# A change to a kernel

A Trainium2 kernel in raw Bass. Each change is traced through the code before it is run; then its result is given, and at the end why.

## The inputs

From the reference program:

~~~python
D_MODEL = 1024
BATCH = 1
SEQ = 512
DEPTH = 1
DEC_BATCH = 1
DEC_SEQ = 64
PAST_LEN = 1024
CHUNK = 64
Q_BLOCK = 128
HEAD_DIM = 64
GW = D_MODEL // 4
GROUP_HEADS = GW // HEAD_DIM
D_MIX = 4 * GW
CONV_WIDTH = 31
GDN_CONV_WIDTH = 4
RWKV_W_LORA = 16
RWKV_A_LORA = 16
RWKV_G_LORA = 32
N_EXPERT_GROUPS = 4
EXPERTS_PER_GROUP = 4
N_EXPERTS = N_EXPERT_GROUPS * EXPERTS_PER_GROUP
TOP_K_IN_GROUP = 2
D_EXPERT = 256
DN_ALPHA = (2 * DEPTH) ** 0.25
DN_BETA = (8 * DEPTH) ** -0.25
LN_EPS = 1e-5
GN_EPS = 64e-5
F32 = jnp.float32
CONV_COLS = 2 * GW
GDN_COLS = 4 * GW + 2 * GROUP_HEADS
RWKV_COLS = 3 * GW + RWKV_W_LORA + RWKV_A_LORA + RWKV_G_LORA
FOX_COLS = 3 * GW + GROUP_HEADS
N_IN = CONV_COLS + GDN_COLS + RWKV_COLS + FOX_COLS
kernel_name = 'hymba_conformer_gdn_rwkv7_fox_hmoe_step'
~~~

The reference program's inputs, by name, type and shape:

~~~text
x_prompt: float32 [1, 512, 1024]
x_sample: float32 [1, 64, 1024]
cache_fox_k: float32 [1, 1, 1024, 4, 64]
cache_fox_v: float32 [1, 1, 1024, 4, 64]
cache_fox_logf: float32 [1, 1, 1024, 4]
state_conv: float32 [1, 1, 30, 256]
state_gdn_conv: float32 [1, 1, 3, 768]
state_gdn: float32 [1, 1, 4, 64, 64]
state_rwkv_shift: float32 [1, 1, 832]
state_rwkv: float32 [1, 1, 4, 64, 64]
w_in: float32 [1, 1024, 3148]
conv_w: float32 [1, 31, 256]
conv_b: float32 [1, 256]
conv_ln_g: float32 [1, 256]
conv_ln_b: float32 [1, 256]
gdn_conv_w: float32 [1, 4, 768]
gdn_a_log: float32 [1, 4]
gdn_dt_bias: float32 [1, 4]
gdn_norm_w: float32 [1, 64]
rwkv_mu: float32 [1, 832]
rwkv_w0: float32 [1, 256]
rwkv_w_up: float32 [1, 16, 256]
rwkv_a0: float32 [1, 256]
rwkv_a_up: float32 [1, 16, 256]
rwkv_g_up: float32 [1, 32, 256]
rwkv_k_k: float32 [1, 256]
rwkv_k_a: float32 [1, 256]
rwkv_r_k: float32 [1, 4, 64]
rwkv_lnx_g: float32 [1, 256]
rwkv_lnx_b: float32 [1, 256]
fox_b_f: float32 [1, 4]
w_out: float32 [1, 1024, 1024]
ln1_g: float32 [1, 1024]
ln1_b: float32 [1, 1024]
router_g_w: float32 [1, 1024, 4]
router_g_b: float32 [1, 4]
router_e_w: float32 [1, 1024, 16]
router_e_b: float32 [1, 16]
exp_w_gate: float32 [1, 16, 1024, 256]
exp_w_up: float32 [1, 16, 1024, 256]
exp_w_down: float32 [1, 16, 256, 1024]
ln2_g: float32 [1, 1024]
ln2_b: float32 [1, 1024]
~~~

## The kernel

This version passes the check below. Parts that the changes do not touch are left out, as marked.

~~~python
from contextlib import ExitStack
import numpy as np
import concourse.bass as bass
from concourse import mybir
F32 = mybir.dt.float32
ALU = mybir.AluOpType
ACT = mybir.ActivationFunctionType
AX = mybir.AxisListType.X
P = 128
D = 1024
KD = D // P
TP, TS = 512, 64
T = TP + TS
HALF = T // 2
HEADS, HD = 4, 64
GW = HEADS * HD
CHUNK = 64
PAST = 1024
CW = 31
CPAD = CW - 1
GTAPS = 4
PAD = GTAPS - 1
HW = 2 * PAD + T
SCOL = 2 * PAD + TP
TILES = [(0, 128), (128, 128), (256, 128), (384, 128), (512, 64)]
PIECES = [(0, TP, PAD), (TP, TS, SCOL)]
NT = len(TILES)
EXPERTS, FF = 16, 256
CAP = 128
FAR = 1e6
GROUPS = 4
DECAY = float(np.exp(-0.5))
ALPHA = 2.0 ** 0.25
LN_EPS, GN_EPS, RMS_EPS, L2_EPS = 1e-5, 64e-5, 1e-6, 1e-6
NEG = -1e30
SMALL, VAL, GATE, BQ, BK, BV, BZ, CR, CK, CV, DQ, DK, DV = 0, 1, 3, 5, 7, 9, 11, 13, 15, 17, 19, 21, 23
NCH = 25
RING = 4
ROWS = slice(96, 108)
TOP, LOW = slice(64, 128), slice(0, 64)
CONST = ["ident", "strict_l", "strict_u", "incl_u", "neg_strict_l", "neg_incl_u", "first_l", "first_u",
         "join2", "join4", "join8", "join16", "join32", "neg_causal", "head_ones", "mean_ones", "shift0", "shift1"]
SEL_G, SEL_F, SEL_PAIR, NSEL = 0, 4, 8, 10
PARAMS = [("conv_w", 2 * CW), ("conv_b", 2), ("conv_g", 2), ("conv_lb", 2), ("gconv_w", 6 * GTAPS),
          ("gnorm", 1), ("mu", 6), ("mu_s", 1), ("w0", 2), ("a0", 2), ("k_k", 2), ("k_a", 2), ("r_k", 2),
          ("lnx_g", 2), ("lnx_b", 2), ("row_bias", 1), ("row_alog", 1), ("row_sign", 1)]
PCOL, NPC = {}, 0
# ... lines 48 to 50 left out
STAGES = {
# ... lines 52 to 59 left out
AFTER = {n: i + 1 for v in STAGES.values() for i, n in enumerate(v.split())}
def own_order(engine, own):
    count = {}
    def mark(instruction, sem=None):
        sem = own if sem is None else sem
        count[sem.name] = count.get(sem.name, 0) + 1
        instruction.then_inc(sem, 1)
    def o(instruction, sem=None):
        mark(instruction, sem)
        sem = own if sem is None else sem
        engine.wait_ge(sem, count[sem.name])
    return o, mark
def step_kernel(nc, a):
    ctx = ExitStack()
    with ctx:
        def sb(name, words):
            return ctx.enter_context(nc.sbuf_tensor(name, [P, words], F32))
        def sem(name):
            return ctx.enter_context(nc.semaphore(name))
        def carve(region, at, *shape):
            n = int(np.prod(shape))
            v = region[:, at:at + n]
            if len(shape) > 1:
                names = "abcd"[:len(shape)]
                v = v.rearrange(f"p ({' '.join(names)}) -> p {' '.join(names)}",
                                **dict(zip(names[1:], shape[1:])))
            assert at + n <= region.shape[1], (region.name, at + n)
            return v, at + n
        def carve_all(region, at, *shapes):
            out = []
            for shape in shapes:
                v, at = carve(region, at, *shape)
                out.append(v)
            return out + [at]
# ... lines 94 to 98 left out
        mixT, _ = carve(rM, 0, 8, T)
        consts, _ = carve(sb("consts", len(CONST) * P), 0, len(CONST), P)
        sel, _ = carve(sb("sel", NSEL * P), 0, NSEL, P)
# ... lines 102 to 105 left out
        ps = ctx.enter_context(nc.psum_tensor("ps", [P, 8, 512], F32))
        def C(name):
            return consts[:, CONST.index(name), :]
        def pp(name, i=0, rows=slice(0, P)):
            at = PCOL[name] + i
            return par[rows, at:at + 1]
        ident = C("ident")
        hb, _ = carve(rH, 0, NCH, HW)
# ... lines 114 to 122 left out
        (rowz, rowt, Fp, Fs, uat) = carve_all(rU, uat0, [T], [T], [TP], [PAST + TS])
        fcache, _ = carve(rM, 4 * T, PAST)
        (kcT, vc, sc0, sc1, pT, vtok, _) = carve_all(
            rX, 0, [2, PAST], [8, GW], [PAST + TS], [PAST + TS], [2, T], [NT, GW])
        sc = [sc0, sc1]
        stat = sb("stat", 64)
        mx, rs = stat[:, 0:2], stat[:, 2:4]
        ealog = stat[:, 4:5]
        (cu, cacc, csig, csq, crs, gacc, _) = carve_all(
            rU, uat, [2, 2 * CPAD + T], [2, CPAD + T], [2, HW], [2, T], [T], [6, PAD + T])
        ccen = csig[:, :, 0:T]
        (gsig, _) = carve_all(rU, uat, [6, PAD + T])
        (gsq, _) = carve(rU, uat, 4, T)
# ... lines 136 to 142 left out
        U = []
# ... lines 144 to 148 left out
        IS, _ = carve(rU, uat + 7 * T, 5, 4, HD)
# ... lines 150 to 158 left out
        slots_x = nc.dram_tensor("slots_x", (EXPERTS * CAP, D), F32, kind="Internal").ap()
        slots_y = nc.dram_tensor("slots_y", (EXPERTS * CAP, D), F32, kind="Internal").ap()
# ... lines 161 to 164 left out
        hs = hg[:, 0, 0:FF]
# ... lines 166 to 171 left out
        idx = ctx.enter_context(nc.sbuf_tensor("slot_index", [P, 2 * NT + 1], mybir.dt.int32))
# ... lines 173 to 182 left out
        S = {n: sem(n) for n in names}
# ... lines 184 to 190 left out
        HEADP = [(h // 2, (h % 2) * HD) for h in range(HEADS)]
        mixer_bank = [0, 4]
        JOINS = ["join2", "join4", "join8", "join16", "join32"]
        def tile_cols(i):
            return PAD + TILES[i][0] if i < 4 else SCOL
        def bank4(b, n, rows=None):
            return ps[0:(rows or n), b, 0:4 * n].rearrange("p (h t) -> p h t", h=4)
        def par_pair(v):
            return v.rearrange("p (pair par) t -> p par pair t", par=2)
        def two_banks(b, n):
            return ps[:, b:b + 2, 0:n]
        def halves(v):
            return v.rearrange("p (u t) -> p u t", u=2)
        def chunks(v):
            return v.rearrange("p c (k t) -> p c k t", t=CHUNK)
        def bcast(v, shape):
            return v.to_broadcast(shape) if not isinstance(v, (int, float)) else v
        def bc_mid(v, k):
            return v.rearrange("p (o t) -> p o t", o=1).to_broadcast([v.shape[0], k, v.shape[1]])
        block = ctx.enter_context(nc.Block())
        @block.sync
        def _(sp):
            sp.dma_start(xT, a["xT"]).then_inc(S["ld_x"], 16)
            for j in range(NCH):
                if j >= RING:
                    sp.wait_ge(S["proj_done"], j - RING + 1)
# ... lines 217 to 221 left out
                if j == BZ + RING:
                    sp.wait_ge(S["evac"], BZ)
                    sp.wait_ge(S["ld_pad"], 16)
                    for k, end in enumerate((PAD + TP, HW)):
                        sp.dma_start(a["o_gconv"][:, k], hb[:, BQ:BQ + 6, end - PAD:end]).then_inc(S["st_gconv"], 16)
            sp.wait_ge(S["shift_rows"], 1)
            sp.dma_start(a["o_shift"], lasts).then_inc(S["st_hb"], 16)
            sp.wait_ge(S["evac"], NCH)
            for t0, n, c0 in PIECES:
                sp.dma_start(a["o_kv"][:, :, t0:t0 + n], hb[:, DK:DK + 4, c0:c0 + n]).then_inc(S["st_hb"], 16)
            sp.wait_ge(S["vec_stage"], AFTER["rows_done"])
            sp.dma_start(a["o_logf"], rowy[104:108, :]).then_inc(S["st_rows"], 16)
            sp.wait_ge(S["u_S"], 18)
# ... lines 235 to 248 left out
            def gate_up(e, loaded):
                sp.dma_start(wgu[e % 2], a["w_gu"][e]).then_inc(loaded[e % 2], 16)
            def down(e, loaded):
                sp.dma_start(wdn[e % 2], a["w_dn"][e]).then_inc(loaded[e % 2], 16)
            def block_rows(e):
                sp.dma_start(xb[e % 2], slots_x[e * CAP:(e + 1) * CAP]).then_inc(ld_xb[e % 2], 16)
# ... lines 255 to 292 left out
        def _(pool):
            o, mark = own_order(pool, S["pool_step"])
            o(nc.gpsimd.memset(zero_rows, 0.0), S["rows_zero"])
            nc.gpsimd.memset(hb[:, :, 0:PAD], 0.0).then_inc(S["pads_zero"], 1)
            nc.gpsimd.memset(Fp, 0.0)
            nc.gpsimd.memset(Fs, 0.0)
            nc.gpsimd.memset(toks, 0.0).then_inc(S["zeros_set"], 1)
            pool.wait_ge(S["proj_done"], NCH)
            pool.dma_start(slots_x.rearrange("(e p) d -> p e d", p=P),
                           zero_rows.rearrange("p (o d) -> p o d", o=1).to_broadcast([P, EXPERTS, D])).then_inc(S["slots_zero"], 16)
            pool.wait_ge(S["o_act"], 20)
            pool.wait_ge(S["vec_stage"], AFTER["w_mix"])
            pool.wait_ge(S["st_hb"], 48)
            pool.wait_ge(S["vec_stage"], AFTER["w_prep"])
            for u in U:
                nc.gpsimd.memset(u["BA"], 0.0)
                o(nc.gpsimd.memset(u["IS"], 0.0))
                for c in range(5):
                    for h in range(HEADS):
                        nc.gpsimd.affine_select(out=u["IS"][LOW, c, h], in_=u["IS"][LOW, c, h],
                                                compare_op=ALU.not_equal, fill=1.0, base=0,
                                                pattern=[[-1, HD]], channel_multiplier=1)
            nc.gpsimd.memset(KA, 0.0).then_inc(S["u_mask"], 1)
            for i, (t0, n) in enumerate(TILES):
                for m, u in enumerate(U):
                    k = 2 * i + m + 1
                    pool.wait_ge(S["u_N"], k)
                    d = u["N"][0:n, :, 0:n]
                    nc.gpsimd.affine_select(out=d, in_=d, compare_op=ALU.not_equal, fill=1.0, base=0,
                                            pattern=[[0, 4], [-1, n]], channel_multiplier=1).then_inc(S["u_diag"], 1)
                for m, u in enumerate(U):
                    k = 2 * i + m + 1
                    pool.wait_ge(S["u_diag"], k)
                    nc.gpsimd.tensor_tensor(u["ED"][0:n, 1, :, 0:n], u["N"][0:n, :, 0:n],
                                            bc_mid(C("first_l")[0:n, 0:n], 4), ALU.mult).then_inc(S["u_D0"], 1)
            pool.wait_ge(S["vec_stage"], AFTER["r_slots"])
            pool.wait_ge(S["slots_zero"], 16)
            for i, (t0, n) in enumerate(TILES):
                for k in range(2):
                    c = k * NT + i
                    pool.indirect_dma_start(slots_x[:, :], bass.IndirectOffsetOnAxis(idx[0:n, c:c + 1], 0), x1[0:n, i], None,
                                            bounds_check=EXPERTS * CAP - 1, oob_is_err=False).then_inc(S["r_scat"], 16)
            pool.wait_ge(S["x_dn"], EXPERTS)
            for k in range(2):
                pool.wait_ge(st_yb[k], 8 * EXPERTS)
            for i, (t0, n) in enumerate(TILES):
                for k in range(2):
                    c = k * NT + i
                    pool.indirect_dma_start(got[0:n, i, k], None, slots_y[:, :], bass.IndirectOffsetOnAxis(idx[0:n, c:c + 1], 0),
                                            bounds_check=EXPERTS * CAP - 1, oob_is_err=False).then_inc(ld_got[i], 16)
        @block.scalar
        def _(act):
            o, mark = own_order(act, S["act_step"])
            A = nc.scalar.activation
# ... lines 347 to 349 left out
            act.dma_start(fcache[ROWS, :], a["f_cache"]).then_inc(S["ld_fcache"], 16)
            act.dma_start(consts, a["consts"]).then_inc(S["ld_const"], 16)
            act.dma_start(sel, a["sel"]).then_inc(S["ld_const"], 16)
            act.dma_start(hb[:, :, SCOL - PAD:SCOL], a["pads"]).then_inc(S["ld_pad"], 16)
            act.dma_start(cu[:, :, CPAD + TP:2 * CPAD + TP], a["conv_state"]).then_inc(S["ld_state"], 16)
            def rows_log():
                act.wait_ge(S["vec_stage"], AFTER["rows_neg"])
                act.wait_ge(S["ld_param"], 48)
                o(A(rowt[ROWS, :], rowt[ROWS, :], ACT.Exp))
                A(ealog[ROWS, :], pp("row_alog", 0, ROWS), ACT.Exp)
                A(rowt[ROWS, :], rowt[ROWS, :], ACT.Ln, bias=1.0).then_inc(S["act_stage"], 1)
            def conv_gate():
                act.wait_ge(S["evac"], GATE + 2)
                act.wait_ge(S["ld_pad"], 16)
                act.wait_ge(S["pads_zero"], 1)
                A(csig, hb[:, GATE:GATE + 2, :], ACT.Sigmoid).then_inc(S["act_stage"], 1)
                act.wait_ge(S["pe_stage"], AFTER["g_decp"])
                A(decG[TOP], ps[TOP, 4, 0:36].rearrange("p (h c) -> p h c", c=9), ACT.Exp).then_inc(S["act_stage"], 1)
            def gdn_per_token():
                act.wait_ge(S["vec_stage"], AFTER["g_tok"])
                A(beta, toks[:, :, 0, 4:8], ACT.Exp)
                A(nbeg, tG, ACT.Exp)
                A(eGL, toks[:, :, 2, 0:4], ACT.Exp).then_inc(S["act_stage"], 1)
            def four_banks(v):
                return v.rearrange("p c (u t) -> p (c u) t", u=2)
            def gdn_decay():
                act.wait_ge(S["pe_stage"], AFTER["g_pairs"])
                A(four_banks(gR), ps[:, 4:8, 0:HALF], ACT.Exp).then_inc(S["act_stage"], 1)
            def conv_square():
                act.wait_ge(S["vec_stage"], AFTER["c_cen"])
                A(csq, ccen, ACT.Square).then_inc(S["act_stage"], 1)
            def conv_norm():
                act.wait_ge(S["pe_stage"], AFTER["c_var"])
                o(A(halves(crs), two_banks(6, HALF), ACT.Ln, bias=LN_EPS))
                A(crs, crs, ACT.Exp, scale=-0.5).then_inc(S["act_stage"], 1)
                act.wait_ge(S["vec_stage"], AFTER["c_lin"])
                A(csq, ccen, ACT.Sigmoid).then_inc(S["act_stage"], 1)
            def gdn_sigmoid():
                act.wait_ge(S["st_conv"], 32)
                act.wait_ge(S["vec_stage"], AFTER["c_done"])
                A(gsig, gacc, ACT.Sigmoid).then_inc(S["act_stage"], 1)
            def gdn_square():
                act.wait_ge(S["vec_stage"], AFTER["g_silu"])
                A(gsq, rG[:, 0:4 * T].rearrange("p (c t) -> p c t", c=4), ACT.Square).then_inc(S["act_stage"], 1)
                A(gz, hb[:, BZ:BZ + 2, :], ACT.Sigmoid).then_inc(S["act_stage"], 1)
            def gdn_rsqrt(c, stage):
                act.wait_ge(S["pe_stage"], AFTER[stage])
                o(A(four_banks(grs[:, c:c + 2]), ps[:, 4:8, 0:HALF], ACT.Ln, bias=L2_EPS))
                A(grs[:, c:c + 2], grs[:, c:c + 2], ACT.Exp, scale=-0.5).then_inc(S["act_stage"], 1)
            def rwkv_lora():
                act.wait_ge(S["vec_stage"], AFTER["w_small"])
                A(xm[0:16, 6], xm[0:16, 6], ACT.Tanh)
                A(xm[64:96, 6], xm[64:96, 6], ACT.Sigmoid).then_inc(S["act_stage"], 1)
            def rwkv_w():
                act.wait_ge(S["pe_stage"], AFTER["w_w"])
                act.wait_ge(S["vec_stage"], AFTER["g_norm"])
                for c in range(2):
                    last = A(halves(wsig[:, c]), two_banks(4 + 2 * c, HALF), ACT.Sigmoid, bias=pp("w0", c))
                last.then_inc(S["act_stage"], 1)
            def rwkv_a():
                act.wait_ge(S["pe_stage"], AFTER["w_a"])
                for c in range(2):
                    last = A(halves(ta[:, c]), two_banks(4 + 2 * c, HALF), ACT.Sigmoid, bias=pp("a0", c))
                last.then_inc(S["act_stage"], 1)
            def rwkv_gate_and_decays():
                act.wait_ge(S["pe_stage"], AFTER["w_gatep"])
                act.wait_ge(S["vec_stage"], AFTER["w_mix"])
                nc.scalar.copy(four_banks(gate), ps[:, 4:8, 0:HALF]).then_inc(S["act_stage"], 1)
                act.wait_ge(S["st_gconv"], 32)
                act.wait_ge(S["vec_stage"], AFTER["w_cum"])
# ... lines 420 to 426 left out
            def rwkv_square():
                act.wait_ge(S["vec_stage"], AFTER["w_cprev"])
                A(ac, tb, ACT.Exp, scale=-DECAY)
                A(Au, wsig, ACT.Exp, scale=-DECAY).then_inc(S["act_stage"], 1)
                act.wait_ge(S["vec_stage"], AFTER["w_k1"])
                A(tb, wsig, ACT.Square).then_inc(S["act_stage"], 1)
            def rwkv_rsqrt():
                act.wait_ge(S["pe_stage"], AFTER["w_ksum"])
                o(A(four_banks(tb), ps[:, 4:8, 0:HALF], ACT.Ln, bias=L2_EPS))
                A(tb, tb, ACT.Exp, scale=-0.5).then_inc(S["act_stage"], 1)
            steps = {0: rows_log, GATE + 1: conv_gate, 5: gdn_per_token, 7: gdn_decay, 12: conv_square,
                     13: conv_norm, 14: gdn_sigmoid, 15: gdn_square, 19: rwkv_a, 20: rwkv_gate_and_decays,
                     21: rwkv_square, 22: rwkv_rsqrt, 18: rwkv_w}
            for j in range(NCH):
# ... lines 441 to 443 left out
                nc.scalar.copy(hb[:, j, PAD + HALF:PAD + TP], ps[:, b + 1, 0:TP - HALF])
                nc.scalar.copy(hb[:, j, SCOL:SCOL + TS], ps[:, b + 1, TP - HALF:HALF]).then_inc(S["evac"], 1)
                if j == 16:
                    gdn_rsqrt(0, "g_sumq")
# ... lines 448 to 450 left out
                elif j in steps:
                    steps[j]()
            act.dma_start(kcT, a["k_cache"]).then_inc(S["ld_cache"], 16)
            act.dma_start(vc, a["v_cache"]).then_inc(S["ld_cache"], 16)
            for i, (t0, n) in enumerate(TILES):
                act.wait_ge(S["vt_pe"], i + 1)
                nc.scalar.copy(vtok[0:n, i], ps[0:n, 6 + i % 2, 0:GW]).then_inc(S["vt_act"], 1)
            units = [(i, h) for i in range(NT) for h in range(HEADS)]
            def exps(u):
                i, h = units[u]
                n = TILES[i][1]
                nk = P * (i + 1) if i < 4 else PAST + TS
                act.wait_ge(S["s_max"], u + 1)
                A(sc[u % 2][0:n, 0:nk], sc[u % 2][0:n, 0:nk], ACT.Exp, bias=mx[0:n, u % 2:u % 2 + 1],
                  accum_out=rs[0:n, u % 2:u % 2 + 1]).then_inc(S["s_exp"], 1)
            exps(0)
            for u, (i, h) in enumerate(units):
                n = TILES[i][1]
                pair, pb = HEADP[h]
                if u + 1 < len(units):
                    exps(u + 1)
                act.wait_ge(S["t_done"], u + 1)
                if i < 4:
                    nc.scalar.copy(pT[:, u % 2, 0:P * (i + 1)], ps[:, 6 + u % 2, 0:P * (i + 1)]).then_inc(S["pt_copied"], 1)
                else:
                    nc.scalar.copy(pT[:, u % 2, 0:512], ps[:, 6 + u % 2, :])
                    nc.scalar.copy(pT[LOW, u % 2, 512:T], ps[LOW, 3 * (u % 2) + 2, 64:128]).then_inc(S["pt_copied"], 1)
                act.wait_ge(S["pv_done"], u + 1)
                t0 = TILES[i][0]
                nc.scalar.copy(mixT[pb:pb + HD, 6 + pair, t0:t0 + n], ps[pb:pb + HD, 3 * (u % 2), 0:n]).then_inc(S["o_act"], 1)
            act.wait_ge(S["u_mask"], 1)
            act.dma_start(U[0]["IS"][TOP, 3], a["s_gdn"]).then_inc(S["ld_state"], 16)
            act.dma_start(U[1]["IS"][TOP, 3], a["s_rwkv"]).then_inc(S["ld_state"], 16)
            act.wait_ge(S["slots_zero"], 16)
            for i, (t0, n) in enumerate(TILES):
                nch = n // CHUNK
# ... lines 487 to 502 left out
                for m, u in enumerate(U):
                    act.wait_ge(S["u_NTp"], k0 + m + 1)
                    nc.scalar.copy(u["NT"][0:n, :, 0:n], bank4(mixer_bank[m] + 1, n)).then_inc(S["u_NTs"], 1)
                for m, u in enumerate(U):
                    act.wait_ge(S["u_TPQp"], k0 + m + 1)
                    nc.scalar.copy(u["TPQ"][0:n], ps[0:n, mixer_bank[m] + 3, :].rearrange("p (h t) -> p h t", h=4)).then_inc(S["u_TPQ"], 1)
                for m, u in enumerate(U):
                    b = mixer_bank[m]
                    act.wait_ge(S["u_OUTp"], k0 + m + 1)
                    src = ps[:, b:b + 2, :].rearrange("p b (h t) -> p (b h) t", h=2)
                    nc.scalar.copy(u["OUT"][LOW, :, 0:P], src[LOW, :, 0:P])
                    nc.scalar.copy(u["OUT"][:, :, P:P + n], src[:, :, P:P + n]).then_inc(S["u_OUTs"], 1)
                for m, u in enumerate(U):
                    act.wait_ge(S["u_Op"], k0 + m + 1)
                    nc.scalar.copy(mixT[:, 2 + 2 * m:4 + 2 * m, t0:t0 + n],
                                   ps[:, mixer_bank[m] + 3, 0:2 * n].rearrange("p (c t) -> p c t", c=2)).then_inc(S["u_O"], 1)
            act.wait_ge(S["u_O"], 2 * NT)
            A(ta, mixT[:, 2:4], ACT.Square).then_inc(S["act_stage"], 1)
            act.wait_ge(S["pe_stage"], AFTER["p_gsum"])
            o(A(ta.rearrange("p c (u t) -> p (c u) t", u=2), ps[:, 0:4, 0:HALF], ACT.Ln, bias=RMS_EPS, scale=1.0 / HD))
            A(ta, ta, ACT.Exp, scale=-0.5).then_inc(S["act_stage"], 1)
            act.wait_ge(S["vec_stage"], AFTER["p_rcen"])
            A(tb, mixT[:, 4:6], ACT.Square).then_inc(S["act_stage"], 1)
            act.wait_ge(S["pe_stage"], AFTER["p_rvar"])
            o(A(tb.rearrange("p c (u t) -> p (c u) t", u=2), ps[:, 0:4, 0:HALF], ACT.Ln, bias=GN_EPS, scale=1.0 / HD))
            A(tb, tb, ACT.Exp, scale=-0.5).then_inc(S["act_stage"], 1)
            for i, (t0, n) in enumerate(TILES):
                act.wait_ge(S["o_var"], i + 1)
                o(A(stat[0:n, 24:25], stat[0:n, 21:22], ACT.Ln, bias=LN_EPS))
                A(stat[0:n, 24:25], stat[0:n, 24:25], ACT.Exp, scale=-0.5).then_inc(S["o_rstd"], 1)
                act.wait_ge(S["o_x1t"], i + 1)
                nc.scalar.copy(x1T[:, :, t0:t0 + n], ps[:, 4:6, 0:4 * n].rearrange("p b (k t) -> p b k t", t=n)).then_inc(S["o_x1T"], 1)
            act.wait_ge(S["vec_stage"], AFTER["o_lg"])
            A(rt[:, 40:60], rt[:, 40:60], ACT.Exp).then_inc(S["o_eg"], 1)
            act.wait_ge(S["vec_stage"], AFTER["o_w2"])
            A(rt[:, 60:65], rt[:, 60:65], ACT.Exp).then_inc(S["o_eg"], 1)
            for e in range(EXPERTS + 2):
                if e < EXPERTS:
                    act.wait_ge(S["x_t"], e + 1)
                    nc.scalar.copy(xbT[e % 2][:, 0:4], ps[:, 0].rearrange("p (k t) -> p k t", k=4)).then_inc(S["x_ta"], 1)
                if 1 <= e <= EXPERTS:
                    act.wait_ge(S["x_gu"], e)
# ... lines 545 to 569 left out
        def _(dve):
            o, mark = own_order(dve, S["vec_step"])
            v = nc.vector
            STT, TT, TSC = v.scalar_tensor_tensor, v.tensor_tensor, v.tensor_scalar
# ... lines 574 to 588 left out
            SCAN = v.tensor_tensor_scan
# ... lines 590 to 605 left out
            NC_ = CPAD + T
# ... lines 607 to 643 left out
            def token_shift(c, stage):
                src = hb[:, CR + c if c < 6 else SMALL]
                m = pp("mu", c) if c < 6 else pp("mu_s")
                d = gate.rearrange("p c t -> p (c t)")[:, 0:PAD + T]
                if c < 6:
                    dve.wait_ge(S["evac"], CR + c + 1)
                o(TT(d, src[:, PAD - 1:HW - 1], src[:, PAD:HW], ALU.subtract))
                for t0, n, c0 in PIECES:
                    o(STT(xm[:, c, t0:t0 + n], d[:, c0 - PAD:c0 - PAD + n], m, src[:, c0:c0 + n], ALU.mult, ALU.add),
                      S["vec_stage"] if stage and t0 == TP else None)
# ... lines 654 to 699 left out
                e = eL[:, c].rearrange("p (k o) -> p k o", o=1).to_broadcast([P, 9, CHUNK])
                o(TT(chunks(Bb)[:, c], chunks(bc)[:, c], e, ALU.mult))
                o(TT(chunks(Kb)[:, c], chunks(kc)[:, c], e, ALU.mult))
            dve.wait_ge(S["pe_stage"], AFTER["w_bonp"])
            o(TT(bonus.rearrange("p c (u t) -> p (c u) t", u=2), xmv.rearrange("p c (u t) -> p (c u) t", u=2),
                 ps[:, 4:8, 0:HALF], ALU.mult), S["vec_stage"])
            units = [(i, h) for i in range(NT) for h in range(HEADS)]
            def scores(u):
                i, h = units[u]
                n = TILES[i][1]
                nk = P * i if i < 4 else PAST
                b, s = 3 * (u % 2), sc[u % 2]
                dve.wait_ge(S["s_done"], u + 1)
                if u >= 2:
                    dve.wait_ge(S["t_done"], u - 1)
                if nk:
                    src = ps[0:n, b, 0:nk] if i < 4 else ps[0:n, b:b + 2, :].rearrange("p b t -> p (b t)")
                    o(TSC(s[0:n, 0:nk], src, HD ** -0.5, None, ALU.mult))
                diag = ps[0:n, b, nk:nk + n] if i < 4 else ps[0:n, b + 2, 0:n]
                o(STT(s[0:n, nk:nk + n], diag, HD ** -0.5, C("neg_causal")[0:n, 0:n], ALU.mult, ALU.add))
                o(v.reduce_max(mx[0:n, u % 2:u % 2 + 1], s[0:n, 0:nk + n], AX))
                o(TSC(mx[0:n, u % 2:u % 2 + 1], mx[0:n, u % 2:u % 2 + 1], -1.0, None, ALU.mult), S["s_max"])
            dve.wait_ge(S["ld_const"], 32)
            scores(0)
            for u, (i, h) in enumerate(units):
                if u + 1 < len(units):
                    scores(u + 1)
                n = TILES[i][1]
                nk = P * (i + 1) if i < 4 else PAST + TS
                dve.wait_ge(S["s_exp"], u + 1)
                o(v.reciprocal(rs[0:n, u % 2:u % 2 + 1], rs[0:n, u % 2:u % 2 + 1]))
                o(TSC(sc[u % 2][0:n, 0:nk], sc[u % 2][0:n, 0:nk], rs[0:n, u % 2:u % 2 + 1], None, ALU.mult), S["p_ready"])
            dve.wait_ge(S["u_mask"], 1)
            dve.wait_ge(S["ld_state"], 48)
            for i, (t0, n) in enumerate(TILES):
                k0 = 2 * i
                nch = n // CHUNK
                g, w = U
# ... lines 738 to 743 left out
                def per_token(x, rows, m=64):
                    return x[rows, i].rearrange("p (h o) -> p h o", o=1).to_broadcast([rows.stop - rows.start, 4, m])
# ... lines 746 to 821 left out
            def layer_norm(x, n, i, var, rstd, g, b, out, done):
                for k in range(2):
                    o(v.bn_stats(bst[0:n, 6 * k:6 * k + 6], x[:, k * 512:(k + 1) * 512]))
                o(v.bn_aggr(stat[0:n, 20:22], bst[0:n, 0:12]), S[var])
                dve.wait_ge(S[rstd], i + 1)
                o(TSC(x, x, stat[0:n, 20:21], stat[0:n, 24:25], ALU.subtract, ALU.mult))
                o(TT(x, x, lnp[g][0:n], ALU.mult))
                o(TT(out, x, lnp[b][0:n], ALU.add), S[done])
# ... lines 830 to 844 left out
            def tmp(*shape):
                nonlocal at
                n = int(np.prod(shape))
                t = rt[:, at:at + n]
                at += n
                if len(shape) > 1:
                    names_ = "abc"[:len(shape)]
                    t = t.rearrange(f"p ({' '.join(names_)}) -> p {' '.join(names_)}", **dict(zip(names_[1:], shape[1:])))
                return t
            def bc4(x):
                return x.rearrange("p (i o) -> p i o", o=1).to_broadcast([P, NT, 4])
            def first_max(values, best, hit):
                o(TT(hit, values, bc4(best), ALU.is_equal))
                free = tmp(NT)
                o(TSC(free, hit[:, :, 0], -1.0, 1.0, ALU.mult, ALU.add))
                for k in range(1, 4):
                    o(TT(hit[:, :, k], hit[:, :, k], free, ALU.mult))
                    o(TT(free, free, hit[:, :, k], ALU.subtract))
# ... lines 863 to 910 left out
            o(v.tensor_copy(idx[:, 0:2 * NT], sl.rearrange("p k i -> p (k i)")), S["vec_stage"])
# ... lines 912 to 956 left out
        def _(pe):
            mm, tr = nc.tensor.matmul, nc.tensor.transpose
            def head_sums(b, src):
                for c in range(2):
                    for h in range(2):
                        last = mm(ps[:, b + 2 * c + h, 0:HALF], C("head_ones"), src[:, c, h * HALF:(h + 1) * HALF],
                                  start=True, stop=True)
                last.then_inc(S["pe_stage"], 1)
            def lora_product(rows):
                for c in range(2):
                    for h in range(2):
                        last = mm(ps[:, 4 + 2 * c + h, 0:HALF], lora[rows, c * P:(c + 1) * P],
                                  xm[rows, 6, h * HALF:(h + 1) * HALF], start=True, stop=True)
                last.then_inc(S["pe_stage"], 1)
            def per_token_rows():
                pe.wait_ge(S["ld_const"], 32)
                pe.wait_ge(S["vec_stage"], AFTER["rows_done"])
                for h in range(HEADS):
                    last = mm(ps[TOP, 4, h * 9:(h + 1) * 9], sel[ROWS, SEL_G + h, 0:64], rowG[ROWS, CHUNK - 1::CHUNK],
                              start=True, stop=True)
                last.then_inc(S["pe_stage"], 1)
                for i, (t0, n) in enumerate(TILES):
                    for k, rows in enumerate((rowy, rowG, rowGL)):
                        at = (3 * i + k) * 12
                        last = mm(ps[0:n, 5, at:at + 12], rows[ROWS, t0:t0 + n], ident[ROWS, ROWS], start=True, stop=True)
                last.then_inc(S["pe_stage"], 1)
            def decay_pairs():
                pe.wait_ge(S["act_stage"], AFTER["g_dec"])
                pe.wait_ge(S["vec_stage"], AFTER["g_tok"])
                for p_ in range(2):
                    for h in range(2):
                        last = mm(ps[:, 4 + 2 * p_ + h, 0:HALF], sel[ROWS, SEL_PAIR + p_, :],
                                  rowG[ROWS, h * HALF:(h + 1) * HALF], start=True, stop=True)
                last.then_inc(S["pe_stage"], 1)
            def conv_mean():
                pe.wait_ge(S["act_stage"], AFTER["g_eg"])
                pe.wait_ge(S["vec_stage"], AFTER["c_taps"])
                for dst, src in ((ps[:, 4, :], (0, TP)), (ps[:, 5, 0:TS], (CPAD + TP, TS))):
                    for c in range(2):
                        last = mm(dst, C("mean_ones"), cacc[:, c, src[0]:src[0] + src[1]], start=(c == 0), stop=(c == 1))
                last.then_inc(S["pe_stage"], 1)
            def conv_var():
                pe.wait_ge(S["act_stage"], AFTER["c_sq"])
                for h in range(2):
                    for c in range(2):
                        last = mm(ps[:, 6 + h, 0:HALF], C("mean_ones"), csq[:, c, h * HALF:(h + 1) * HALF],
                                  start=(c == 0), stop=(c == 1))
                last.then_inc(S["pe_stage"], 1)
            def gdn_q_sums():
                pe.wait_ge(S["act_stage"], AFTER["g_sq"])
                head_sums(4, gsq[:, 0:2])
            def gdn_k_sums():
                pe.wait_ge(S["act_stage"], AFTER["g_rsq"])
                head_sums(4, gsq[:, 2:4])
            def rwkv_w():
                pe.wait_ge(S["act_stage"], AFTER["g_rs"])
                lora_product(slice(0, 16))
            def rwkv_a():
                pe.wait_ge(S["act_stage"], AFTER["w_sg"])
                lora_product(slice(32, 48))
            def rwkv_gate():
                pe.wait_ge(S["act_stage"], AFTER["w_asig"])
                lora_product(slice(64, 96))
            def rwkv_k_sums():
                pe.wait_ge(S["act_stage"], AFTER["w_sq"])
                head_sums(4, tb)
# ... lines 1023 to 1041 left out
            for i, (t0, n) in enumerate(TILES):
                if i >= 2:
                    pe.wait_ge(S["vt_act"], i - 1)
                c0 = tile_cols(i)
                for pair in range(2):
                    last = tr(ps[0:n, 6 + i % 2, pair * P:(pair + 1) * P], hb[:, DV + pair, c0:c0 + n], ident)
                last.then_inc(S["vt_pe"], 1)
            units = [(i, h) for i in range(NT) for h in range(HEADS)]
            def scores(u):
                i, h = units[u]
                n, c0, b = TILES[i][1], tile_cols(i), 3 * (u % 2)
                pair, pb = HEADP[h]
                r = slice(pb, pb + HD)
                if u >= 2:
                    pe.wait_ge(S["o_act"], u - 1)
                if i < 4:
                    segs = [(hb[r, DK + pair, PAD:PAD + P * (i + 1)], Fp[:, 0:P * (i + 1)])]
                else:
                    pe.wait_ge(S["ld_cache"], 32)
                    segs = [(kcT[r, pair, 0:512], Fs[:, 0:512]), (kcT[r, pair, 512:PAST], Fs[:, 512:PAST]),
                            (hb[r, DK + pair, SCOL:SCOL + TS], Fs[:, PAST:])]
                for k, (keys, f) in enumerate(segs):
                    nk = keys.shape[1]
                    mm(ps[0:n, b + k, 0:nk], hb[r, DQ + pair, c0:c0 + n], keys, start=True, stop=False)
                    last = mm(ps[0:n, b + k, 0:nk], sel[:, SEL_F + h, 0:n], f, start=False, stop=True)
                last.then_inc(S["s_done"], 1)
            pe.wait_ge(S["vec_stage"], AFTER["rows_done"])
            pe.wait_ge(S["vt_act"], NT)
            scores(0)
            for u, (i, h) in enumerate(units):
                n, b = TILES[i][1], 3 * (u % 2)
                pair, pb = HEADP[h]
                if u + 1 < len(units):
                    scores(u + 1)
                pe.wait_ge(S["p_ready"], u + 1)
                if u >= 2:
                    pe.wait_ge(S["pt_copied"], u - 1)
                s = sc[u % 2]
                if i < 4:
                    for k in range(i + 1):
                        last = tr(ps[:, 6 + u % 2, k * P:(k + 1) * P], s[:, k * P:(k + 1) * P], ident)
                else:
                    for k in range(8):
                        tr(ps[:, 6 + u % 2, k * n:(k + 1) * n], s[0:n, k * P:(k + 1) * P], ident[0:n, 0:n])
                    last = tr(ps[LOW, b + 2, 64:128], s[0:n, PAST:], ident[0:n, 0:n])
                last.then_inc(S["t_done"], 1)
                pe.wait_ge(S["pt_copied"], u + 1)
                hs = slice(h * HD, (h + 1) * HD)
                out = ps[pb:pb + HD, b, 0:n]
                if i < 4:
                    for k in range(i + 1):
                        last = mm(out, vtok[:, k, hs], pT[:, u % 2, k * P:(k + 1) * P], start=(k == 0), stop=(k == i))
                else:
                    for k in range(8):
                        mm(out, vc[:, k, hs], pT[:, u % 2, k * n:(k + 1) * n], start=(k == 0), stop=False)
                    last = mm(out, vtok[LOW, 4, hs], pT[LOW, u % 2, 512:T], start=False, stop=True)
                last.then_inc(S["pv_done"], 1)
            pe.wait_ge(S["o_act"], len(units))
            g, w = U
            for i, (t0, n) in enumerate(TILES):
                k0 = 2 * i
                nch = n // CHUNK
                ts = slice(t0, t0 + n)
                if i >= 1:
# ... lines 1106 to 1146 left out
                for s in range(len(JOINS)):
# ... lines 1148 to 1154 left out
                    for m, u in enumerate(U):
                        b = mixer_bank[m]
                        pe.wait_ge(S["u_T1"], k0 * 5 + 2 * s + m + 1)
                        E_, D_ = u["ED"][0:n, 0], u["ED"][0:n, 1]
# ... lines 1159 to 1170 left out
                for m, u in enumerate(U):
                    b = mixer_bank[m]
                    pe.wait_ge(S["u_TPQ"], k0 + m + 1)
                    R_ = (gR, Ru)[m]
# ... lines 1175 to 1213 left out
            def x1_transposes(i):
                t0, n = TILES[i]
                pe.wait_ge(S["o_x1"], i + 1)
                if i:
                    pe.wait_ge(S["o_x1T"], i)
                for k in range(KD):
                    last = tr(ps[:, 4 + k // 4, (k % 4) * n:(k % 4 + 1) * n], x1[0:n, i, k * P:(k + 1) * P], ident[0:n, 0:n])
                last.then_inc(S["o_x1t"], 1)
# ... lines 1222 to 1248 left out
            def block_in(e):
                pe.wait_ge(ld_xb[e % 2], 16 * (e // 2 + 1))
                if e:
                    pe.wait_ge(S["x_ta"], e)
                    pe.wait_ge(S["x_tv"], e)
                for k in range(KD):
                    last = tr(ps[:, k // 4, (k % 4) * P:(k % 4 + 1) * P], xb[e % 2][:, k * P:(k + 1) * P], ident)
                last.then_inc(S["x_t"], 1)
# ... lines 1257 to 1311 left out
OUTS = {"o_y": (T, D), "o_gconv": (P, 2, 6, PAD), "o_shift": (P, 2, 7), "o_kv": (P, 4, T), "o_logf": (HEADS, T),
# ... lines 1313 to 1315 left out
    same = i // CHUNK == j // CHUNK
# ... lines 1317 to 1331 left out
def row_selectors():
    s = np.zeros((P, NSEL, P), np.float32)
    for h in range(HEADS):
        s[96 + h, SEL_G + h, :] = 1.0
        s[104 + h, SEL_F + h, :] = -float(HD) ** 0.5
        s[96 + h, SEL_PAIR + h // 2, (h % 2) * HD:(h % 2 + 1) * HD] = 1.0
    return s
def layout(x):
# ... lines 1340 to 1349 left out
    A, B, Cc, Dd = w[:, :nA], w[:, nA:nA + nB], w[:, nA + nB:nA + nB + nC], w[:, nA + nB + nC:]
# ... lines 1351 to 1370 left out
    def put(name, arr):
        arr = np.asarray(arr, f32)
        if arr.ndim == 1:
            arr = arr[:, None]
        k = arr.shape[1]
        a3 = arr.reshape(-1, P, k).transpose(1, 0, 2).reshape(P, -1)
        par[:, PCOL[name]:PCOL[name] + a3.shape[1]] = a3
# ... lines 1378 to 1403 left out
    o["slot_c"] = np.concatenate([(ij[:, None] < ij[None, :]).astype(f32), np.ones((P, P), f32),
                                  np.tile(np.arange(EXPERTS, dtype=f32) * CAP, (P, 1))], 1)
# ... lines 1406 to 1427 left out
def kernel(**inputs):
    import concourse.bacc as _bacc
    from concourse.bass_utils import run_bass_kernel_spmd as _run
    nc = _bacc.Bacc("TRN2", target_bir_lowering=False, num_devices=1)
    arrays = {f"in_{k}": v for k, v in layout(inputs).items()}
    a = {k[3:]: nc.dram_tensor(k, v.shape, F32, kind="ExternalInput").ap() for k, v in arrays.items()}
    a.update({k: nc.dram_tensor(k, s, F32, kind="ExternalOutput").ap() for k, s in OUTS.items()})
    step_kernel(nc, a)
    r = _run(nc, [arrays], core_ids=[0])
    return restore(r.results[0])
~~~

## The check

Each version is built for the chip and then run in the instruction-level simulator with its race detector on. The run must end, and the outputs must be finite and agree with the reference within bounds. A version can fail by a data race, a semaphore race, a deadlock, NaN or inf, wrong values, a read of memory that it has not written, or a refusal by the build. The simulator fills memory that was never written with NaN and refuses most reads of bytes that still belong to an earlier tile.

## Change 1, to the kernel above

~~~diff
--- before.py
+++ after.py
@@ -126,7 +126,7 @@
             rX, 0, [2, PAST], [8, GW], [PAST + TS], [PAST + TS], [2, T], [NT, GW])
         sc = [sc0, sc1]
         stat = sb("stat", 64)
-        mx, rs = stat[:, 0:2], stat[:, 2:4]
+        mx, rs = stat[:, 40:44], stat[:, 44:48]
         ealog = stat[:, 4:5]
         (cu, cacc, csig, csq, crs, gacc, _) = carve_all(
             rU, uat, [2, 2 * CPAD + T], [2, CPAD + T], [2, HW], [2, T], [T], [6, PAD + T])
@@ -207,6 +207,19 @@
             return v.to_broadcast(shape) if not isinstance(v, (int, float)) else v
         def bc_mid(v, k):
             return v.rearrange("p (o t) -> p o t", o=1).to_broadcast([v.shape[0], k, v.shape[1]])
+        UNITS, LONG = NT * HEADS, 4 * HEADS
+        def heads_n(u):
+            return TILES[u // HEADS][1]
+        def heads_keys(u):
+            return P * (u // HEADS + 1) if u < LONG else PAST + TS
+        def score_bank(u):
+            n, nk = heads_n(u), heads_keys(u)
+            if u < LONG:
+                return ps[0:n, u % 4, 0:nk]
+            b = 3 * (u % 2)
+            return ps[0:n, b:b + 3, :].rearrange("p b t -> p (b t)")[:, 0:nk]
+        def out_bank(u):
+            return 4 + u % 2 if u < LONG else 3 * (u % 2)
         block = ctx.enter_context(nc.Block())
         @block.sync
         def _(sp):
@@ -300,7 +313,7 @@
             pool.wait_ge(S["proj_done"], NCH)
             pool.dma_start(slots_x.rearrange("(e p) d -> p e d", p=P),
                            zero_rows.rearrange("p (o d) -> p o d", o=1).to_broadcast([P, EXPERTS, D])).then_inc(S["slots_zero"], 16)
-            pool.wait_ge(S["o_act"], 20)
+            pool.wait_ge(S["o_act"], UNITS)
             pool.wait_ge(S["vec_stage"], AFTER["w_mix"])
             pool.wait_ge(S["st_hb"], 48)
             pool.wait_ge(S["vec_stage"], AFTER["w_prep"])
@@ -455,29 +468,38 @@
             for i, (t0, n) in enumerate(TILES):
                 act.wait_ge(S["vt_pe"], i + 1)
                 nc.scalar.copy(vtok[0:n, i], ps[0:n, 6 + i % 2, 0:GW]).then_inc(S["vt_act"], 1)
-            units = [(i, h) for i in range(NT) for h in range(HEADS)]
             def exps(u):
-                i, h = units[u]
-                n = TILES[i][1]
-                nk = P * (i + 1) if i < 4 else PAST + TS
+                n, nk = heads_n(u), heads_keys(u)
                 act.wait_ge(S["s_max"], u + 1)
-                A(sc[u % 2][0:n, 0:nk], sc[u % 2][0:n, 0:nk], ACT.Exp, bias=mx[0:n, u % 2:u % 2 + 1],
-                  accum_out=rs[0:n, u % 2:u % 2 + 1]).then_inc(S["s_exp"], 1)
+                if u >= 2:
+                    act.wait_ge(S["t_done"], u - 1)
+                c = slice(u % 4, u % 4 + 1)
+                A(sc[u % 2][0:n, 0:nk], score_bank(u), ACT.Exp, bias=mx[0:n, c], scale=HD ** -0.5,
+                  accum_out=rs[0:n, c]).then_inc(S["s_exp"], 1)
+            def output(u):
+                i, h = divmod(u, HEADS)
+                t0, n = TILES[i]
+                pair, pb = HEADP[h]
+                act.wait_ge(S["pv_done"], u + 1)
+                nc.scalar.copy(mixT[pb:pb + HD, 6 + pair, t0:t0 + n], ps[pb:pb + HD, out_bank(u), 0:n]).then_inc(S["o_act"], 1)
             exps(0)
-            for u, (i, h) in enumerate(units):
-                n = TILES[i][1]
-                pair, pb = HEADP[h]
-                if u + 1 < len(units):
+            for u in range(UNITS):
+                if u + 1 <= LONG:
                     exps(u + 1)
+                nk = heads_keys(u)
                 act.wait_ge(S["t_done"], u + 1)
-                if i < 4:
-                    nc.scalar.copy(pT[:, u % 2, 0:P * (i + 1)], ps[:, 6 + u % 2, 0:P * (i + 1)]).then_inc(S["pt_copied"], 1)
+                if u >= 2:
+                    act.wait_ge(S["pv_done"], u - 1)
+                if u < LONG:
+                    nc.scalar.copy(pT[:, u % 2, 0:nk], ps[:, 6 + u % 2, 0:nk]).then_inc(S["pt_copied"], 1)
                 else:
                     nc.scalar.copy(pT[:, u % 2, 0:512], ps[:, 6 + u % 2, :])
-                    nc.scalar.copy(pT[LOW, u % 2, 512:T], ps[LOW, 3 * (u % 2) + 2, 64:128]).then_inc(S["pt_copied"], 1)
-                act.wait_ge(S["pv_done"], u + 1)
-                t0 = TILES[i][0]
-                nc.scalar.copy(mixT[pb:pb + HD, 6 + pair, t0:t0 + n], ps[pb:pb + HD, 3 * (u % 2), 0:n]).then_inc(S["o_act"], 1)
+                    nc.scalar.copy(pT[LOW, u % 2, 512:T], ps[LOW, out_bank(u) + 2, 64:128]).then_inc(S["pt_copied"], 1)
+                if u:
+                    output(u - 1)
+                if LONG <= u < UNITS - 1:
+                    exps(u + 1)
+            output(UNITS - 1)
             act.wait_ge(S["u_mask"], 1)
             act.dma_start(U[0]["IS"][TOP, 3], a["s_gdn"]).then_inc(S["ld_state"], 16)
             act.dma_start(U[1]["IS"][TOP, 3], a["s_rwkv"]).then_inc(S["ld_state"], 16)
@@ -703,32 +725,23 @@
             dve.wait_ge(S["pe_stage"], AFTER["w_bonp"])
             o(TT(bonus.rearrange("p c (u t) -> p (c u) t", u=2), xmv.rearrange("p c (u t) -> p (c u) t", u=2),
                  ps[:, 4:8, 0:HALF], ALU.mult), S["vec_stage"])
-            units = [(i, h) for i in range(NT) for h in range(HEADS)]
-            def scores(u):
-                i, h = units[u]
-                n = TILES[i][1]
-                nk = P * i if i < 4 else PAST
-                b, s = 3 * (u % 2), sc[u % 2]
+            def negative_max(u):
                 dve.wait_ge(S["s_done"], u + 1)
-                if u >= 2:
-                    dve.wait_ge(S["t_done"], u - 1)
-                if nk:
-                    src = ps[0:n, b, 0:nk] if i < 4 else ps[0:n, b:b + 2, :].rearrange("p b t -> p (b t)")
-                    o(TSC(s[0:n, 0:nk], src, HD ** -0.5, None, ALU.mult))
-                diag = ps[0:n, b, nk:nk + n] if i < 4 else ps[0:n, b + 2, 0:n]
-                o(STT(s[0:n, nk:nk + n], diag, HD ** -0.5, C("neg_causal")[0:n, 0:n], ALU.mult, ALU.add))
-                o(v.reduce_max(mx[0:n, u % 2:u % 2 + 1], s[0:n, 0:nk + n], AX))
-                o(TSC(mx[0:n, u % 2:u % 2 + 1], mx[0:n, u % 2:u % 2 + 1], -1.0, None, ALU.mult), S["s_max"])
-            dve.wait_ge(S["ld_const"], 32)
-            scores(0)
-            for u, (i, h) in enumerate(units):
-                if u + 1 < len(units):
-                    scores(u + 1)
-                n = TILES[i][1]
-                nk = P * (i + 1) if i < 4 else PAST + TS
+                m = mx[0:heads_n(u), u % 4:u % 4 + 1]
+                o(v.reduce_max(m, score_bank(u), AX))
+                o(TSC(m, m, -HD ** -0.5, None, ALU.mult), S["s_max"])
+            negative_max(0)
+            negative_max(1)
+            for u in range(UNITS):
+                if u + 2 <= LONG:
+                    negative_max(u + 2)
+                n, nk = heads_n(u), heads_keys(u)
+                r = rs[0:n, u % 4:u % 4 + 1]
                 dve.wait_ge(S["s_exp"], u + 1)
-                o(v.reciprocal(rs[0:n, u % 2:u % 2 + 1], rs[0:n, u % 2:u % 2 + 1]))
-                o(TSC(sc[u % 2][0:n, 0:nk], sc[u % 2][0:n, 0:nk], rs[0:n, u % 2:u % 2 + 1], None, ALU.mult), S["p_ready"])
+                o(v.reciprocal(r, r))
+                o(TSC(sc[u % 2][0:n, 0:nk], sc[u % 2][0:n, 0:nk], r, None, ALU.mult), S["p_ready"])
+                if LONG <= u < UNITS - 1:
+                    negative_max(u + 1)
             dve.wait_ge(S["u_mask"], 1)
             dve.wait_ge(S["ld_state"], 48)
             for i, (t0, n) in enumerate(TILES):
@@ -1046,49 +1059,57 @@
                 for pair in range(2):
                     last = tr(ps[0:n, 6 + i % 2, pair * P:(pair + 1) * P], hb[:, DV + pair, c0:c0 + n], ident)
                 last.then_inc(S["vt_pe"], 1)
-            units = [(i, h) for i in range(NT) for h in range(HEADS)]
             def scores(u):
-                i, h = units[u]
-                n, c0, b = TILES[i][1], tile_cols(i), 3 * (u % 2)
+                i, h = divmod(u, HEADS)
+                n, c0 = heads_n(u), tile_cols(i)
                 pair, pb = HEADP[h]
                 r = slice(pb, pb + HD)
-                if u >= 2:
-                    pe.wait_ge(S["o_act"], u - 1)
-                if i < 4:
+                if u < LONG:
+                    if u >= 4:
+                        pe.wait_ge(S["s_exp"], u - 3)
                     segs = [(hb[r, DK + pair, PAD:PAD + P * (i + 1)], Fp[:, 0:P * (i + 1)])]
+                    b = u % 4
                 else:
-                    pe.wait_ge(S["ld_cache"], 32)
+                    if u == LONG:
+                        pe.wait_ge(S["ld_cache"], 32)
+                        pe.wait_ge(S["s_exp"], LONG - 1)
+                    else:
+                        pe.wait_ge(S["s_exp"], LONG)
+                        pe.wait_ge(S["o_act"], LONG if u == LONG + 1 else u - 1)
                     segs = [(kcT[r, pair, 0:512], Fs[:, 0:512]), (kcT[r, pair, 512:PAST], Fs[:, 512:PAST]),
                             (hb[r, DK + pair, SCOL:SCOL + TS], Fs[:, PAST:])]
+                    b = 3 * (u % 2)
                 for k, (keys, f) in enumerate(segs):
                     nk = keys.shape[1]
-                    mm(ps[0:n, b + k, 0:nk], hb[r, DQ + pair, c0:c0 + n], keys, start=True, stop=False)
-                    last = mm(ps[0:n, b + k, 0:nk], sel[:, SEL_F + h, 0:n], f, start=False, stop=True)
+                    diag = k == len(segs) - 1
+                    mm(ps[0:n, b + k, 0:nk], hb[r, DQ + pair, c0:c0 + n], keys, start=True, stop=False,
+                       skip_group_check=True)
+                    last = mm(ps[0:n, b + k, 0:nk], sel[:, SEL_F + h, 0:n], f, start=False, stop=not diag,
+                              skip_group_check=True)
+                    if diag:
+                        last = mm(ps[0:n, b + k, nk - n:nk], ident[0:n, 0:n], C("neg_causal")[0:n, 0:n],
+                                  start=False, stop=True, skip_group_check=True)
                 last.then_inc(S["s_done"], 1)
-            pe.wait_ge(S["vec_stage"], AFTER["rows_done"])
-            pe.wait_ge(S["vt_act"], NT)
-            scores(0)
-            for u, (i, h) in enumerate(units):
-                n, b = TILES[i][1], 3 * (u % 2)
-                pair, pb = HEADP[h]
-                if u + 1 < len(units):
-                    scores(u + 1)
+            def transposes(u):
+                n, s = heads_n(u), sc[u % 2]
                 pe.wait_ge(S["p_ready"], u + 1)
                 if u >= 2:
                     pe.wait_ge(S["pt_copied"], u - 1)
-                s = sc[u % 2]
-                if i < 4:
-                    for k in range(i + 1):
-                        last = tr(ps[:, 6 + u % 2, k * P:(k + 1) * P], s[:, k * P:(k + 1) * P], ident)
-                else:
-                    for k in range(8):
-                        tr(ps[:, 6 + u % 2, k * n:(k + 1) * n], s[0:n, k * P:(k + 1) * P], ident[0:n, 0:n])
-                    last = tr(ps[LOW, b + 2, 64:128], s[0:n, PAST:], ident[0:n, 0:n])
+                for k in range(heads_keys(u) // P):
+                    last = tr(ps[:, 6 + u % 2, k * n:(k + 1) * n], s[0:n, k * P:(k + 1) * P], ident[0:n, 0:n])
+                if u >= LONG:
+                    last = tr(ps[LOW, out_bank(u) + 2, 64:128], s[0:n, PAST:], ident[0:n, 0:n])
                 last.then_inc(S["t_done"], 1)
+            def values(u):
+                i, h = divmod(u, HEADS)
+                n = heads_n(u)
+                pair, pb = HEADP[h]
+                hs = slice(h * HD, (h + 1) * HD)
                 pe.wait_ge(S["pt_copied"], u + 1)
-                hs = slice(h * HD, (h + 1) * HD)
-                out = ps[pb:pb + HD, b, 0:n]
-                if i < 4:
+                if 2 <= u < LONG:
+                    pe.wait_ge(S["o_act"], u - 1)
+                out = ps[pb:pb + HD, out_bank(u), 0:n]
+                if u < LONG:
                     for k in range(i + 1):
                         last = mm(out, vtok[:, k, hs], pT[:, u % 2, k * P:(k + 1) * P], start=(k == 0), stop=(k == i))
                 else:
@@ -1096,7 +1117,20 @@
                         mm(out, vc[:, k, hs], pT[:, u % 2, k * n:(k + 1) * n], start=(k == 0), stop=False)
                     last = mm(out, vtok[LOW, 4, hs], pT[LOW, u % 2, 512:T], start=False, stop=True)
                 last.then_inc(S["pv_done"], 1)
-            pe.wait_ge(S["o_act"], len(units))
+            for u in range(3):
+                scores(u)
+            for u in range(UNITS):
+                if u + 3 < LONG:
+                    scores(u + 3)
+                if u == LONG - 2:
+                    scores(LONG)
+                transposes(u)
+                if u:
+                    values(u - 1)
+                if LONG <= u < UNITS - 1:
+                    scores(u + 1)
+            values(UNITS - 1)
+            pe.wait_ge(S["o_act"], UNITS)
             g, w = U
             for i, (t0, n) in enumerate(TILES):
                 k0 = 2 * i
~~~

### Trace

1. Hunks in order.
- `mx`, `rs` move to `stat[:, 40:44]` and `[44:48]`, four slots each.
- New helpers `score_bank` (bank u%4; for u≥16 three banks from 3*(u%2)) and `out_bank` (4+u%2; for u≥16 3*(u%2)); UNITS=20, LONG=16.
- Pool: `o_act` wait 20 becomes UNITS, the same value.
- ScalarE: Exp reads PSUM directly with scale; new `t_done` and `pv_done` waits; output copy lags one unit.
- VectorE: `scores` becomes `negative_max`, reading PSUM; the `ld_const` and `t_done` waits go.
- TensorE: mask added by a third matmul; loop split into scores, transposes and values; `pe.wait_ge(S["vec_stage"], AFTER["rows_done"])` and `pe.wait_ge(S["vt_act"], NT)` are removed.

2. `stat` columns 40 to 48 fit in 64 words and miss the printed uses at 4:5, 20:22 and 24:25. Other uses may sit in left-out lines.

3. Removed wait on `rows_done`. `Fp` and `Fs` are read by the score matmuls. `per_token_rows` holds the same wait on TensorE before its matmuls. Its call is in left-out lines 1023 to 1041, ahead of the attention block. The `ld_const` wait on VectorE guarded `neg_causal`, now read by TensorE, and `per_token_rows` also has `pe.wait_ge(S["ld_const"], 32)`. Both close if that call comes first.

4. Removed wait `vt_act >= 5`: what orders ScalarE's `vtok` copies against TensorE? ScalarE copies banks 6/7 into `vtok[0:n, i]` and increments `vt_act` five times. TensorE's transpose loop waits `vt_act >= i-1`, so at most 3. Copies i=3 (bank 7) and i=4 (bank 6) have no direct wait any more.
- `transposes(0)` writes bank 6 after `p_ready >= 1`, which follows `s_exp >= 1`, the completion of `exps(0)` on ScalarE.
- `exps(0)` is issued after the copies and never waits on `vt_act`. The Trainium skill, PSUM — Partial Sum Buffer, states that ScalarE's queue is strict FIFO and that an increment attached to an engine instruction fires on its completion. The copy's PSUM read comes before an Exp of 128 columns, which additionally waited for `s_max` and is followed by two VectorE operations.
- The unchanged code has a semaphore chain of this form: `pe.wait_ge(S["u_NTs"]...)`-style waits are left out, so no comparison is drawn. The order here rests on in-order execution on ScalarE, carried by `s_exp` to VectorE and by `p_ready` to TensorE.
- `vtok` reads: `values(0)` follows `pt_copied >= 1`, again a later ScalarE instruction. `vtok[:, 3]` is first read at u=12, `vtok[LOW, 4]` at u=16. The write and the read are on different engines with a later ScalarE increment between them.
This closes on queue order, with some residual risk.

5. Banks 0 to 3 at the start. `scores(0..3)` write banks 0 to 3; before, units used 0 and 3. Bank use during the projection is in left-out lines. TensorE's `vt` transposes read `hb[:, DV+pair]`, chunks 23 and 24, the last evacuations, so an `evac` wait must come before them. That wait would cover banks 1 and 2 as well as 0 and 3, but it is not printed.

6. Banks 4 and 5, new as `out_bank` for u<16. VectorE reads `ps[:, 4:8, 0:HALF]` in the `bonus` product through `o(...)`, which waits for its completion. `negative_max(0)` follows, then `s_max`, `s_exp`, `p_ready`, then `values(0)` writes bank 4. That chain orders the write.

7. Score bank reuse. `scores(u)` for 4≤u<16 waits `s_exp >= u-3`: `exps(u-4)` has finished, and its `s_max` wait covers the reduce of the same bank. VectorE and ScalarE never read one bank together, since `exps(u)` follows `s_max >= u+1`.
- `scores(16)` writes banks 0, 1, 2 after `s_exp >= 15`, units 12, 13, 14 done. Unit 15 sits in bank 3, untouched.
- `scores(17)` writes banks 3, 4, 5 after `s_exp >= 16` (unit 15) and `o_act >= 16` (outputs 14 and 15 in banks 4, 5).
- `scores(18)` writes banks 0 to 2 after `o_act >= 17`: `output(16)` is done, and `values(16)` waited `pt_copied >= 17` for the bank 2 copy. `scores(19)` needs `o_act >= 18`, symmetric.
- `transposes(16)` writes bank 2 columns 64:128 after `p_ready >= 17`, so `exps(16)` has read it. `values(16)` overwrites bank 0 later still.

8. Deadlock around the switch.
- TensorE trip 14: `scores(16)` needs `s_exp >= 15`. `exps(14)` is in ScalarE trip 13 and needs `s_max >= 15` and `t_done >= 13`; `transposes(12)` was issued at trip 12. VectorE issues `negative_max(14)` in trip 12. Met.
- VectorE trip 14: `negative_max(16)` needs `s_done >= 17`, just produced, then `p_ready` 15 frees `transposes(14)`.
- ScalarE trip 15: `exps(16)` needs `t_done >= 15`, met. Then `t_done >= 16` and `output(14)` (`values(14)`, TensorE trip 15).
- Trip 16: TensorE does `transposes(16)`, `values(15)`, and `scores(17)` waits `o_act >= 16`. ScalarE copies pT, runs `output(15)`, then `exps(17)`. VectorE runs `negative_max(17)` after `p_ready` 17. No cycle.
- Trip 17: `transposes(17)`, `values(16)`, and `scores(18)` waits `o_act >= 17`, given by `output(16)` in ScalarE trip 17 after `pv_done >= 17`. Trips 18 and 19 repeat this, and the tails give `o_act` = 20.
- Increments come in unit order: `s_done` 0..15, 16, 17..19, with `s_max` and `s_exp` alike.

9. SBUF rings. `exps(u)` writes `sc[u%2]` after `t_done >= u-1`. The pT copy waits `pv_done >= u-1`; `values(u-2)` is issued in TensorE trip u-1, before `transposes(u)`. `mx[u%4]` is rewritten after `s_done >= u+1`, which implies `exps(u-4)` is done (for 16: `s_exp >= 15`; for 17 to 19: 16). `rs[u%4]`: `exps(u)` follows `t_done >= u-1`, hence `p_ready >= u-1`. `values(u)` waits `o_act >= u-1` for banks 4/5.

10. Values. Exp computes exp(s/8 − max(s)/8), with bias `-HD ** -0.5 * max`. The mask matmul is ident.T @ `neg_causal`, added on columns nk−n:nk without `start`, where the first matmul set the written bits, so it accumulates. −1e30/8 gives 0 after Exp. For u≥16 the flat 1088 columns span two full banks plus columns 0:64 of the third, all written, and the ScalarE PSUM limit of 4K elements holds. Transposes: `heads_keys(u) // P` is i+1 with n=128, or 8 with n=64, as before.

11. The score group mixes contraction sizes 64, 128 and n in one bank. The mask matmul has K=128 or 64 at partition 0, directly after a K=128 matmul that occupies all rows, so two row tiles do not overlap there. The meaning of `skip_group_check` is not printed.

12. Weighing. No certain fault was found. The riskiest access is `transposes(0)` writing bank 6 after the last `vtok` copy without the `vt_act` wait; it is closed by `pe.wait_ge(S["p_ready"], u + 1)` through `s_exp`. The forecast is a pass, with a data race there as the next most likely result.

Verdict before the run: it passes the check (chance of passing: 66 in 100).

### Result

The version failed with a data race.

~~~text
PsumBankConflict: PSUM bank conflict (core 0): PE WRITE(ps) and the earlier PE WRITE(ps) both use PSUM bank 5, partitions 0-31, and nothing orders them: the earlier instruction is PE instruction #618 and engine PE is only synchronized with PE instructions through #613. PSUM collision: two Tensor Engine matmuls from different row tiles (stationary operands at SBUF partitions 64 and 0, tiling mode 64x64) write the same PSUM bank quadrant (partitions 0-63 and 0-63) without ordering. The PE array runs different row tiles of one tiling mode concurrently; on trn2 this is NRT error 1004 (PSUM_COLLISION) at 4 or more fp32 columns per matmul and silently wrong sums at 1-2 columns.
Prior Instruction I-4104 :  PE Matmult out=[dt.float32@ps_set+2560:[[4096, 64], [1, 64]]] in=[dt.float32@r_proj_set+943940:[[14550, 64], [1, 64]], dt.float32@r_proj_set+942776:[[14550, 64], [1, 64]]] start_tensor_calc=True stop_tensor_calc=False tile_size=(64, 64) tile_position=(64, 0) 
Current Instruction I-4106 :  PE Matmult out=[dt.float32@ps_set+2560:[[4096, 64], [1, 64]]] in=[dt.float32@consts_set+1664:[[2304, 64], [1, 64]], dt.float32@consts_set:[[2304, 64], [1, 64]]] start_tensor_calc=False stop_tensor_calc=True tile_size=(64, 64) tile_position=(0, 0)  update:S[s_done]++1
~~~

## Trying a fix

Bank 5, partitions 0-63, is the third score segment of unit 17: `b = 3 * (u % 2)` is 3 and `k` is 2. Head 1 has `pb` 64, so I-4104, the key product, has its stationary query at partition 64: tile_size (64, 64), tile_position (64, 0). I-4106 is the added mask product, with `ident[0:n, 0:n]` stationary and n=64: 64x64 at (0, 0). The 128-row `SEL_F` product stands between them, but the checker takes it as no ordering; PE is synchronized only through #613, while the earlier write is #618. Step 11 trusted that product. Unit 19 repeats the pattern in bank 5. The mask product can leave the 64-row tile at partition 0. Contracting all 128 partitions does this at one place, without a wait inside the group.

~~~diff
--- before.py
+++ after.py
@@ -1088,5 +1088,5 @@
                               skip_group_check=True)
                     if diag:
-                        last = mm(ps[0:n, b + k, nk - n:nk], ident[0:n, 0:n], C("neg_causal")[0:n, 0:n],
+                        last = mm(ps[0:n, b + k, nk - n:nk], ident[:, 0:n], C("neg_causal")[:, 0:n],
                                   start=False, stop=True, skip_group_check=True)
                 last.then_inc(S["s_done"], 1)
~~~

The mask product now spans all array rows, as the `SEL_F` product does, so no 64x64 tile at row 0 follows one at row 64 in a group. Rows 64 to 127 of `ident[:, 0:64]` are zero and the mask constants are finite, so the sum is unchanged; for n=128 the operands are identical. No count or space changes. The later 64-row transposes and value products follow semaphore waits. The remaining risk is a fault after unit 17 that this one hid. Chance of passing: 86 in 100.

The patched version passed the check.

The run confirms that the 128-row mask product clears the bank conflict and keeps the values within bounds; the patched version was not run on a chip. It cures the fault, since no second 64-row tile remains in the group, and gives up no overlap or part of the change. The forecast's zero rows of `ident` and finite mask constants rest on left-out lines. No other printed place needs mending.

## Why change 1 failed

The rule is in the message and in the Trainium skill, PSUM — Partial Sum Buffer: two TensorE writes from different row tiles of one tiling mode must not share a bank quadrant unordered. Before the change, VectorE added the mask after `s_done`, so within the score group only the 128-row `sel` matmul followed the key product in its bank. Whether the 128-row matmul in the middle would keep the pair apart on a chip was not run.

The trace in hindsight. Step 11 raised the right question and closed it wrongly: "directly after a K=128 matmul that occupies all rows, so two row tiles do not overlap there". It compared the mask matmul only with its neighbour and assumed that a 128-row matmul in between acts as a barrier. It gave the first matmul of the group its contraction size, 64, but never its start partition, which `HEADP` sets to 64 for odd heads.

Step 12 therefore ranked the wrong access as riskiest. The removed `vt_act` wait is also absent from the patched version, where the simulator accepted it.

To carry over. When a change adds a matmul with fewer than 128 contraction rows to a PSUM bank, list tile size and start partition for every matmul that writes the same quadrants of that bank and that no semaphore wait on TensorE orders before it, for each head and for the short tile. Do not treat a 128-row matmul between two row tiles of one size as ordering them.
